# A change to a kernel

A Trainium2 kernel in raw Bass. Each change is traced through the code before it is run; then its result is given, and at the end why.

## The inputs

From the reference program:

~~~python
D_MODEL = 1024
BATCH = 1
SEQ = 512
DEPTH = 2
CHUNK = 64
Q_BLOCK = 128
EPS = 1e-6
MLA_HEADS = 6
MLA_Q_RANK = 256
MLA_KV_RANK = 128
MLA_NOPE = 64
MLA_ROPE = 32
MLA_V = 64
ROPE_THETA = 10000.0
DIFF_HEADS = 6
DIFF_QK = 32
DIFF_V = 2 * DIFF_QK
CH_HEADS = 4
CH_HD = 64
CH_LEFT = 8
CH_BAND = (CH_LEFT + 1) * CHUNK
REL_MAX = 256
N_REL = REL_MAX + CHUNK
MLA_WIDTH = MLA_HEADS * MLA_V
DIFF_WIDTH = DIFF_HEADS * DIFF_V
CH_WIDTH = CH_HEADS * CH_HD
MIX_WIDTH = MLA_WIDTH + DIFF_WIDTH + CH_WIDTH
IN_MLA = MLA_Q_RANK + MLA_KV_RANK + MLA_ROPE
IN_DIFF = 2 * DIFF_HEADS * 2 * DIFF_QK + DIFF_HEADS * DIFF_V
IN_CH = 3 * CH_WIDTH
IN_WIDTH = IN_MLA + IN_DIFF + IN_CH
D_FF = 2816
CONV_W = 3
DEPTH_2 = 1
N_HEADS_ATTN = 8
HEAD_DIM = 64
D_ATTN = N_HEADS_ATTN * HEAD_DIM
D_SSM = D_MODEL // 2
SSM_GROUP = 16
N_SSM_GROUPS = D_SSM // SSM_GROUP
SSM_STATE = 64
DT_MIN = 1e-3
DT_MAX = 1e-1
N_EXPERT_GROUPS = 4
EXPERTS_PER_GROUP = 8
TOP_K = 2
D_EXPERT = D_MODEL // 4
def setup_inputs(seed=0):
    out = dict(first_inputs(seed))
    for name, value in second_inputs(seed + 1).items():
        if name != "x":
            out[name + "_2"] = value
    return out
def setup_inputs(seed=0):
    import zlib
    import numpy as np
    out = dict(_drawn_inputs(seed))
    spreads = {}
    factors = {'mla_q_norm': 3.001,
     'mla_kv_norm': 2.957,
     'diff_norm': 3.172,
     'mla_out_norm': 2.887,
     'chunk_out_norm': 4.49,
     'norm_mix_g_2': 2.827,
     'q_norm_g_2': 7.855,
     'k_norm_g_2': 5.667,
     'ssm_A_re_2': 64.0,
     'ssm_B_im_2': 2.765,
     'ssm_C_re_2': 2.673,
     'b_router_group_2': 29.057,
     'b_router_expert_2': 8.0,
     'ssm_C_im_2': 2.835,
     'norm_ffn_g_2': 3.905}
    for name, (base, spread) in spreads.items():
        noise = np.random.default_rng([zlib.crc32(name.encode()), seed]).standard_normal(out[name].shape)
        drawn = base * np.exp(spread * noise) if base else spread * noise
        out[name] = __import__('jax').numpy.asarray(drawn.astype(out[name].dtype))
    for name, factor in factors.items():
        out[name] = (out[name] * factor).astype(out[name].dtype)
    return out
~~~

## The kernel

This version passes the check below. Parts that the changes do not touch are left out, as marked.

~~~python
import math
from contextlib import ExitStack
import concourse.bass as bass
from concourse import mybir
F32 = mybir.dt.float32
F32R = mybir.dt.float32r
I32 = mybir.dt.int32
ALU = mybir.AluOpType
ACT = mybir.ActivationFunctionType
AX_X = mybir.AxisListType.X
P = 128
T = 512
D = 1024
KD = D // P
NQ = T // P
# ... lines 16 to 21 left out
JF = D_FF // P
MLA_SCALE = (NOPE + ROPE) ** -0.5
DIFF_SCALE = DIFF_QK ** -0.5
CH_SCALE = CH_HD ** -0.5
MASKED = -1e30
VCOLS = DIFF_H * DIFF_V + CH_H * CH_HD
SLOT = 2 * KD * P
RING = 3
FEATURE_BLOCKS = 7
TOKEN_BLOCKS = 3
BLOCKS_PROJ = FEATURE_BLOCKS + TOKEN_BLOCKS
BLOCKS_MLA = 2
BLOCKS_OUT = 4
BLOCKS_FFN_IN = JF
BLOCKS_FFN_OUT = 2 * KD
BLOCK_MLA = BLOCKS_PROJ
BLOCK_OUT = BLOCK_MLA + BLOCKS_MLA
BLOCK_FFN_IN = BLOCK_OUT + BLOCKS_OUT
BLOCK_FFN_OUT = BLOCK_FFN_IN + BLOCKS_FFN_IN
LAYER_BLOCKS = BLOCK_FFN_OUT + BLOCKS_FFN_OUT
assert LAYER_BLOCKS % RING == 0
BODY = 2 * RING
OUT_BUFFER = [n % 3 if n < BLOCKS_FFN_OUT - 2 else n % 2 for n in range(BLOCKS_FFN_OUT)]
ACTS_FIRST = 19
SPLIT_FFN = BLOCKS_PROJ + BLOCKS_OUT
SPLIT_OUT = SPLIT_FFN + JF
SPLITS = SPLIT_OUT + BLOCKS_FFN_OUT
# ... lines 49 to 62 left out
CON = {}
# ... lines 64 to 73 left out
TILE_OF_PAIR = (3, 4, 5, 6, 7, 0, 1, 2)
FIRST_CHUNK = DIFF_H * NQ
FIRST_MLA = FIRST_CHUNK + CH_H * NQ
PBLOCKS = []
# ... lines 78 to 83 left out
HEADS = MLA_H + DIFF_H + CH_H
NMAPS = len(MAPS)
NPB = len(PBLOCKS)
assert NPB == HEADS * NQ
PAIR = 2 * NQ
PAIRS = HEADS // 2
# ... lines 90 to 96 left out
VALUE_LAG = LAG + 2
LAG2 = 3
VALUE_LAG2 = LAG2 + 2
SMALL = [(name, h) for h in range(MLA_H) for name in ("uq", "uk")] + [("uv", tc) for tc in range(NQ)]
# ... lines 101 to 106 stand in the diff
    for t in range(NPB + VALUE_LAG + NQ):
        ahead = t | 1 if t < FIRST_MLA else t
        while scored < NMAPS and (t >= NPB or scored <= max(PBLOCKS[min(ahead, NPB - 1)][3])):
            order.append(("scores", scored))
            scored += 1
        pair, kc = divmod(t - VALUE_LAG - PAIR + 1, PAIR)
        if 0 <= pair < PAIRS and kc < NQ:
            order.append(("heads", pair, kc))
        if LAG <= t < NPB + LAG:
# ... lines 116 to 128 stand in the diff
    out += [("ffn_half", 0), ("ffn_half", 1), ("ffn_out", 0), ("ffn_out", 1)]
    out += [(name, m) for m in range(2, KD) for name in ("ffn_half", "ffn_out")]
# ... lines 131 to 133 left out
PLACE = {name: n + 1 for n, name in enumerate(LAYER_OUT)}
# ... lines 135 to 142 left out
def done(l, *name):
    return l * PER_LAYER + (PER_LAYER + PLACE[name])
# ... lines 145 to 167 left out
SSM = D // 2
SG, SC, SN = 32, 16, 64
ST = SG * SN // P
SPC = 2 * SC
# ... lines 172 to 221 left out
def attention2_order():
    order = []
# ... lines 224 to 284 left out
OUT_NORM_TILES = [(3, 4), (4, 5), (5, 6), (6, 8), (0, 3)]
PLAIN = 2
SPLIT_ORDER = tuple(range(PLAIN, KD)) + tuple(range(PLAIN))
TILE_ORDER = (SPLIT_ORDER, TILE_OF_PAIR, SPLIT_ORDER)
assert TILE_OF_PAIR == tuple(k for lo, hi in OUT_NORM_TILES for k in range(lo, hi))
def build(nc, a, out):
    with ExitStack() as ctx:
        def sb(name, shape, dt=F32):
            return ctx.enter_context(nc.sbuf_tensor(name, shape, dt))
        def sem(name):
            return ctx.enter_context(nc.semaphore(name))
        def second_names(*parts):
            with ExitStack() as place:
                return [place.enter_context(nc.sbuf_tensor(name, shape, dt)) for name, shape, dt in parts]
        x = sb("x", [P, KD, T])
        w_low, ring = [None] * RING, [None] * RING
# ... lines 301 to 310 left out
        gdiff = sb("gdiff", [P, 3])
# ... lines 312 to 316 left out
        (h_low,) = second_names(("h_low", [P, KD, T], F32R))
        h = sb("h", [P, KD, T])
        (w_low[0],) = second_names(("w_low0", [P, SLOT], F32R))
        ring[0] = sb("ring0", [P, SLOT])
        (experts,) = second_names(("experts", [P, EXPERT_SLOTS * EXPERT_WORDS], F32))
        w_high = second_names(("before_w_high", [P, 6 * T], F32), *[(f"w_high{n}", [P, SLOT], F32R) for n in range(2)])[1:]
        spare_high, _, tmp_high = second_names(("spare_high", [P, CH_H, T], F32R), ("between_highs", [P, 10 * T], F32),
                                             ("tmp_high", [P, 2, T], F32R))
        w2_first = second_names(*[(f"w2_first{n}", [P, SLOT], F32R) for n in range(2)])
# ... lines 326 to 328 left out
        trig = extra[:, 4 * T:5 * T]
        pos_i = extra[:, 5 * T:6 * T].bitcast(I32)
# ... lines 331 to 336 stand in the diff
        act_low, _, act_high_first = second_names(
            ("act_low", [P, JF, T], F32R), ("between", [P, 6 * T], F32), ("act_high_first", [P, IN_WORK, T], F32R))
        tail = second_names(("before_tail", [P, 44 * T - 2 * NQ * P - 256], F32), ("tail", [P, 2 * NQ * P + 256], F32))[1]
        work = sb("work", [P, 22 * 1024])
        used = [0]
        def part(words):
            used[0] += words
            assert used[0] <= 22 * 1024
            return work[:, used[0] - words:used[0]]
# ... lines 346 to 352 left out
        pt = [x[:, NQ * n:NQ * (n + 1), :] for n in range(2)]
        pt += [part(NQ * T).rearrange("p (c t) -> p c t", c=NQ) for _ in range(2)]
# ... lines 355 to 365 stand in the diff
        s5r, s5cr, s5ci, s5nci, s5ang, s5sc, s5a, s5b, s5den, s5t = (
            s5[:, 0, :], s5[:, 1, :], s5[:, 2, :], s5[:, 3, :], s5[:, 4:6, :], s5[:, 6:8, :], s5[:, 8:10, :],
            s5[:, 10:12, :], s5[:, 12, :], s5[:, 13:15, :])
        vpow = sb("vpow", [P, 9, 2, ST])
        (wf_split,) = second_names(("wf_split", [P, 2, KD * FH], F32R))
        sb("wf_place", [P, 2, KD * FH])
        cmix_high = second_names(*[(f"cmix_high{n}", [P, T], F32R) for n in range(2)])
        cmix = [sb(f"cmix{n}", [P, ST * SPC]) for n in range(2)]
        (rt_high,) = second_names(("rt_high", [P, 2, T], F32R))
        rt = sb("rt", [P, 9, NQ, NE])
        act_high = [act_high_first[:, n, :] for n in range(IN_WORK)] + [spare_high[:, n, :] for n in range(CH_H)]
        act_high += [tmp_high[:, n, :] for n in range(2)] + [v[:] for v in cmix_high] + [rt_high[:, n, :] for n in range(2)]
        act_high += [rstd_high[:]] + [h_high[:, n, :] for n in range(JF - EARLY)]
        sum_tiles = [work[:, (JF + 1 + n) * T:(JF + 2 + n) * T] for n in range(5)]
        table_tmp = [work[:, (41 + n) * T:(42 + n) * T] for n in range(3)]
        both_gains = s5[:, 17, 0:KD]
        joint_gains = s5[:, 18, 0:KD]
        eps_squared = s5[:, 19, 0:1]
        late_square = work[:, 28 * T - 5 * T // 2:28 * T - T // 2]
        assert (EARLY_EXPERTS * EXPERT_WORDS + KD * 2 * DE) - (4 + 1 + 1 + EXTRA_PROBS) * T - P * NQ * (NQ + 1) // 2 == 28 * T - 5 * T // 2
        def square_tiles(i, part=0):
            if i == FFN2:
                return late_square[:, 0:T], (late_square[:, T:2 * T], rstd[:, 0, :])
            if part:
                return rstd[:, 0, :], (sum_tiles[3], sum_tiles[4])
            return sum_tiles[0], (sum_tiles[1], sum_tiles[2])
        used[0] = 0
        qa = part(FH * T).rearrange("p (h t) -> p h t", h=FH)
        ka = part(FH * T).rearrange("p (h t) -> p h t", h=FH)
        va = part(NQ * FH * FD).rearrange("p (c v) -> p c v", c=NQ)
# ... lines 396 to 453 left out
        bank = [ctx.enter_context(nc.psum_tensor(f"bank{b}", [P, T], F32)) for b in range(8)]
        def c(name, n=None):
            lo, hi = CON[name]
            return con[:, lo:hi] if n is None else con[:, lo + n:lo + n + 1]
        def c2(name, n=None):
            lo, hi = CON2[name]
            return con2[:, lo:hi] if n is None else con2[:, lo + n:lo + n + 1]
        def g(name, n):
            lo = PAR[name][0]
            return par[:, lo + n:lo + n + 1]
        pe_done = sem("pe_done")
# ... lines 465 to 475 left out
        arrived = [sem(f"arrived{s}") for s in range(RING)]
# ... lines 477 to 488 left out
        token_out = sem("token_out")
# ... lines 490 to 500 left out
        second_scaled = sem("second_scaled")
        mixed_maps = sem("mixed_maps")
# ... lines 503 to 508 stand in the diff
        x_added = sem("x_added")
        h_rounded = sem("h_rounded")
        h_split = sem("h_split")
        w_rounded = sem("w_rounded")
        w_split = sem("w_split")
# ... lines 514 to 597 left out
        def _(sp):
# ... lines 599 to 610 left out
            for l in range(LAYERS):
# ... lines 612 to 638 left out
                with sp.Fori(1, JF // RING) as r:
                    for s in range(RING):
                        sp.wait_ge(pe_done, r * (2 * RING) + (done(l, "ffn_in", s, 1) - 2 * RING))
                        slot = (BLOCK_FFN_IN + s) % RING
# ... lines 643 to 734 left out
        def _(pe):
            order = []
            def finish(ins, *name):
                order.append(name)
                return ins.then_inc(pe_done, 1)
            def weights(l, n):
                pe.wait_ge(arrived[n % RING], l * (LAYER_BLOCKS // RING * 16) + 16 * (n // RING + 1))
                return ring[n % RING]
            def keep_busy(dst, count):
                for _ in range(count):
                    pe.matmul(dst[:], c("ones"), con[:, 0:T], start=True, stop=True)
            def norm_sum(i, dst, *name, part=0, idle=None):
# ... lines 747 to 752 left out
                finish(pe.matmul(dst[:], c("ones"), pair[(KD - 1) % 2], start=False, stop=True), *name)
            pe.sem_inc(pe_done, PER_LAYER)
            pe.wait_ge(con_in, 16)
            for l in range(LAYERS):
                if l:
                    norm_sum(l * 2, bank[7], "norm", 0, idle=bank[6])
                else:
                    for k in range(KD):
                        pe.wait_ge(squares, squares_at(0, k))
# ... lines 762 to 780 stand in the diff
                        pe.wait_ge(normed, l * (2 * KD) + (norm * KD + k + 1))
                        for s in range(2):
                            ins = pe.matmul(bank[s][:], w[:, (k * 2 + s) * P:(k * 2 + s + 1) * P], h[:, k, :], start=k == 0, stop=False)
                    finish(ins, "plain", norm)
                    pe.wait_ge(w_split, l * SPLITS + (n0 + 1))
                    for k in range(PLAIN, KD):
                        pe.wait_ge(h_split, l * (3 * KD) + (i * KD + k - PLAIN + 1))
                        for s in range(2):
                            ins = three(bank[s][:], w_high[0], w_low[n % RING], slice((k * 2 + s) * P, (k * 2 + s + 1) * P), k, k)
                            if k == KD - 1:
                                finish(ins, *names[s])
                def wait_plain(i, p):
                    if p >= KD - PLAIN:
                        pe.wait_ge(h_split, l * (3 * KD) + (i * KD + p + 1))
                first_two_plain(0, 0, 0, 0, [("feature", 0), ("feature", 1)])
                for n in range(1, FEATURE_BLOCKS):
                    pe.wait_ge(w_split, l * SPLITS + (n + 1))
# ... lines 798 to 813 left out
                def token_tile(b, tc):
# ... lines 815 to 818 left out
                    if tc == 0:
                        pe.wait_ge(w_split, l * SPLITS + (n + 1))
                    if t >= 2:
                        pe.wait_ge(token_out, l * (4 * NQ) + (t - 1))
# ... lines 823 to 829 left out
                def up_tile(name, n):
                    if name == "uq":
                        w = weights(l, BLOCK_MLA)
                        pe.wait_ge(token_out, l * (4 * NQ) + TOKEN_BLOCKS * NQ)
# ... lines 834 to 843 left out
                    else:
                        w = weights(l, BLOCK_MLA + 1)
                        pe.wait_ge(uq_out, l * (2 * MLA_H) + 2 * MLA_H)
                        pe.wait_ge(token_out, l * (4 * NQ) + TOKEN_BLOCKS * NQ + n)
# ... lines 848 to 850 left out
                for name in attention_order():
                    step, n = name[0], name[1]
                    if step == "scores":
# ... lines 854 to 866 left out
                        elif kind == "diff":
# ... lines 868 to 874 left out
                        finish(ins, "scores", n)
                    elif step == "token":
# ... lines 877 to 882 stand in the diff
                            pe.wait_ge(turned, l * NPB + (n - 1))
                        else:
# ... lines 885 to 887 left out
                        else:
                            pe.wait_ge(scaled, l * (NPB - DIFF_H * NQ) + (n - FIRST_CHUNK + 1))
# ... lines 890 to 893 left out
                    else:
                        kind, kc = PBLOCKS[PAIR * n][0], name[2]
                        o = bank[5]
                        if kc == 0:
                            pe.wait_ge(turned, l * NPB + PAIR * (n + 1))
                            pe.wait_ge(token_out, l * (4 * NQ) + (4 * NQ if kind == "mla" else TOKEN_BLOCKS * NQ))
                            if n:
                                pe.wait_ge(head_out, l * PAIRS + n)
                        v_all, first = (vm, DIFF_H + CH_H) if kind == "mla" else (vt, 0)
                        for s_ in range(2):
                            at = (2 * n + s_ - first) * MLA_V
# ... lines 905 to 918 stand in the diff
                        m = 2 * b + s
# ... lines 920 to 926 stand in the diff
                def ffn_in(slot, j, jj, used_up):
                    par_ = jj % 2
                    pe.wait_ge(w_split, j + (l * SPLITS + (SPLIT_FFN + 1)))
                    for s in range(2):
                        if used_up is not None:
                            pe.wait_ge(conv_done, used_up + s)
                        for p, k in enumerate(SPLIT_ORDER):
                            if isinstance(j, int) and j == 1 and s == 0:
                                wait_plain(2, p)
                            ins = three(bank[2 * par_ + s][:], w_high[par_], w_low[slot], slice((k * 2 + s) * P, (k * 2 + s + 1) * P), k, p)
# ... lines 937 to 950 left out
                def ffn_out(m, lo, hi):
                    n = 2 * m + lo // (JF // 2)
                    high, low = w_high[OUT_BUFFER[n]], w_low[(BLOCK_FFN_OUT + n) % RING]
                    dst = bank[4 + m % 2][:]
                    pe.wait_ge(w_split, l * SPLITS + (SPLIT_OUT + n + 1))
# ... lines 956 to 971 left out
                for m in range(2, KD):
                    pe.wait_ge(x_added, l * (2 * KD) + (KD + m - 1))
# ... lines 974 to 980 left out
            def weights2(n):
                pe.wait_ge(arrived[n % RING], RING0 + 16 * (n // RING + 1))
# ... lines 983 to 987 left out
            pe.wait_ge(w_split, U_SPLIT)
            for k in range(KD):
                pe.wait_ge(h_split, H2_SPLITS + k + 1)
# ... lines 991 to 994 left out
            def mid_tile(i):
                name, n = MID_TILES[i][0], B2_MID + i // 2
                high, low = mid_high[i // 2 % 2], w_low[n % RING]
                dst = bank[i % 2]
                if i % 2 == 0:
                    pe.wait_ge(w_split, MID_SPLIT + i // 2)
# ... lines 1001 to 1098 left out
            for name in attention2_order():
                step, n = name[0], name[1]
# ... lines 1101 to 1292 left out
        def _(pool):
# ... lines 1294 to 1317 left out
            def power_table(st):
                def step(ins):
# ... lines 1320 to 1425 left out
        def _(act):
            def root(i):
                act.activation(rstd[:, 0, :], bank[7][:], ACT.Ln, scale=1.0 / D, bias=c("eps")).then_inc(logs, 1)
                act.wait_ge(logs, i + 1)
                act.activation(rstd[:, 1, :], rstd[:, 0, :], ACT.Exp, scale=-0.5).then_inc(rstd_ready, 1)
# ... lines 1431 to 1438 left out
            for k in range(KD):
                act.wait_ge(x_in[k * X_PARTS // KD], 16)
                act.activation(h[:, k, :], x[:, k, :], ACT.Square).then_inc(squares, 1)
            for l in range(LAYERS):
                def round_weights(n, par_, words=SLOT, lo=0, at=l):
                    act.wait_ge(arrived[n % RING], at * (LAYER_BLOCKS // RING * 16) + 16 * (n // RING + 1))
                    act.activation(w_high[par_][:, lo:words], ring[n % RING][:, lo:words], ACT.Copy).then_inc(w_rounded, 1)
# ... lines 1446 to 1450 left out
                for k in TILE_ORDER[0]:
                    act.wait_ge(normed, l * (2 * KD) + (k + 1))
                    act.activation(h_high[:, k, :], h[:, k, :], ACT.Copy).then_inc(h_rounded, 1)
                act.wait_ge(lam_step, l * 5 + 2)
                act.activation(lam[:, 2:4], lam[:, 0:2], ACT.Exp).then_inc(lam_exp, 1)
                if l == 0:
                    act.wait_ge(con2_in, 16)
                    act.activation(s5[:, 15, :], c2("log_dt"), ACT.Exp).then_inc(s5_act, 1)
                for t in range(14):
                    if l == 0 and t == 3:
                        act.wait_ge(s5_step, 2)
                        act.activation(s5r, s5a[:, 0, :], ACT.Exp).then_inc(s5_act, 1)
# ... lines 1463 to 1468 left out
                    if t < 3:
                        act.activation(cqkv[:, t, :], bank[t % 4][:], ACT.Copy).then_inc(feature_out, 1)
                    elif t == 3:
                        act.wait_ge(roped, l * (MLA_H + 2) + 1)
                        act.activation(stat[:, 0, 0:1], c("eps"), ACT.Copy).then_inc(feature_out, 1)
                        act.wait_ge(feature_out, l * 14 + 3)
                        for k in range(3):
                            act.activation(sq3[:, k, :], cqkv[:, k, :], ACT.Square).then_inc(mla_squares, 1)
                    else:
                        scale = 1.0 if 7 <= t < 10 or t >= 12 else (c("diff_q", t - 4) if t < 7 else CH_SCALE)
                        dst = {4: 0, 5: 1, 6: 2, 7: 3, 8: 4, 9: 5, 10: 6, 11: 7, 12: 8, 13: 9}[t]
                        act.activation(qk[:, dst, :], bank[t % 4][:], ACT.Copy, scale=scale).then_inc(feature_out, 1)
                    if t % 2 and t < 13:
                        round_weights((t + 3) // 2, (t + 3) // 2 % 2)
                def mla_roots():
                    act.wait_ge(pe_done, done(l, "sum_q", 0))
                    act.activation(tmp[2][:], bank[4][:], ACT.Ln, scale=1.0 / Q_RANK, bias=c("eps")).then_inc(mla_logs, 1)
                    act.wait_ge(pe_done, done(l, "sum_kv", 0))
                    act.activation(tmp[3][:], bank[3][:], ACT.Ln, scale=1.0 / KV_RANK, bias=c("eps")).then_inc(mla_logs, 1)
                    act.wait_ge(mla_logs, l * 2 + 2)
                    act.activation(tmp[2][:], tmp[2][:], ACT.Exp, scale=-0.5).then_inc(mla_rstd, 1)
                    act.activation(tmp[3][:], tmp[3][:], ACT.Exp, scale=-0.5).then_inc(mla_rstd, 1)
                def up_copy(name, n):
                    act.wait_ge(pe_done, done(l, name, n))
                    if name == "uq":
                        act.activation(qm[0:NOPE, n, :], bank[6][0:NOPE, :], ACT.Copy, scale=MLA_SCALE).then_inc(uq_out, 1)
                    else:
                        act.activation(km[0:NOPE, n, :], bank[6][0:NOPE, :], ACT.Copy).then_inc(uq_out, 1)
                def turn(t):
                    kind, hd, i, maps = PBLOCKS[t]
                    act.wait_ge(pe_done, done(l, "turn", t))
                    pair = t // PAIR
                    if t == 0 and l:
                        act.wait_ge(x_parked, 16 * l)
                    if t == PAIR:
                        act.wait_ge(pe_done, done(l, "token", TOKEN_BLOCKS - 1, NQ - 1))
                    if t % PAIR == 0 and pair >= 2:
                        act.wait_ge(pe_done, done(l, "heads", pair - 2, NQ - 1))
# ... lines 1507 to 1512 stand in the diff
                    t = PBLOCK_OF[u]
                    if u == PBLOCKS[t][3][0] and BETWEEN.get(t - 1, ("",))[0] in ("uq", "uk"):
                        up_copy(*BETWEEN[t - 1])
                    act.wait_ge(maxed, l * NMAPS + (u + 1))
                    act.activation(probs[u % PBUF][:, 0:nk], probs[u % PBUF][:, 0:nk], ACT.Exp, bias=stat[:, 0, u:u + 1],
                                   scale=-1.0, accum_out=rsum[:, u:u + 1]).then_inc(exped, 1)
                    if u < PBLOCKS[t][3][-1]:
                        continue
                    if t == 0:
                        round_weights(FEATURE_BLOCKS + 1, (FEATURE_BLOCKS + 1) % 2)
                    elif t == 2:
                        mla_roots()
# ... lines 1525 to 1530 stand in the diff
                        turn(copied)
# ... lines 1532 to 1555 stand in the diff
                        round_weights(BLOCK_OUT + m // 2 + 2, m // 2 % 2, lo=PLAIN * 2 * P if m == 5 else 0)
                    act.wait_ge(x_added, l * (2 * KD) + (m + 1))
                    square(l * 2 + 1, m)
                round_weights(BLOCK_FFN_IN + 1, 1)
                act.wait_ge(pe_done, done(l, "norm", 1))
                root(l * 2 + 1)
                def conv_tap(j, par_, ready, free):
                    for s in range(2):
# ... lines 1564 to 1566 left out
                        act.activation(conv[2 * par_ + s], bank[2 * par_ + s][:], ACT.Identity,
                                       scale=conv_g(2, s, j), bias=conv_g(3, s, j)).then_inc(conv_base, 1)
# ... lines 1569 to 1576 left out
                for p, k in enumerate(TILE_ORDER[2]):
                    act.wait_ge(normed, l * (2 * KD) + (KD + k + 1))
                    act.activation(h_high[:, k, :], h[:, k, :], ACT.Copy).then_inc(h_rounded, 1)
                words = block_words(BLOCK_FFN_OUT)
                def round_acts(lo, hi):
                    for n in range(lo, hi):
                        act.wait_ge(ffn_act, l * JF + (n + 1))
                        act.activation(act_high[n], act_ff[:, n, :], ACT.Copy).then_inc(act_rounded, 1)
# ... lines 1585 to 1605 left out
                if l + 1 == LAYERS:
                    act.wait_ge(s5_step, S5_STEPS)
                    act.activation(joint_gains, joint_gains, ACT.Ln, bias=c("eps")).then_inc(s5_act, 1)
                    act.wait_ge(s5_act, 4)
                    act.activation(joint_gains, joint_gains, ACT.Exp, scale=0.5).then_inc(s5_act, 1)
                    act.wait_ge(s5_act, 5)
                for m in range(KD):
# ... lines 1613 to 1626 left out
                    act.wait_ge(x_added, l * (2 * KD) + (KD + m + 1))
# ... lines 1628 to 1640 left out
            act.activation(sum_tiles[1], bank[7][:], ACT.Ln, scale=1.0 / D, bias=c("eps")).then_inc(final_log, 1)
# ... lines 1642 to 1740 left out
            for u in range(FH * NQ):
                nk = (u % NQ + 1) * P
                act.wait_ge(maxed2, u + 1)
                act.activation(probs2[:, u % PBUF2, 0:nk], probs2[:, u % PBUF2, 0:nk], ACT.Exp, bias=stat[:, 0, u:u + 1],
                               scale=-1.0, accum_out=rsum[:, u:u + 1]).then_inc(exped2, 1)
# ... lines 1746 to 1810 left out
        def _(dve):
            step = [0]
# ... lines 1813 to 1895 left out
                s5_do(dve.tensor_tensor(eps_squared, c("eps"), c("eps"), ALU.mult))
                s5_do(dve.tensor_tensor(joint_gains, c("final_norm"), c("final_norm"), ALU.mult))
                assert made[0] == S5_STEPS
            for l in range(LAYERS):
                def lower(slot, par_, words, count, lo=0):
                    dve.wait_ge(w_rounded, count)
                    dve.tensor_tensor(w_low[slot][:, lo:words], ring[slot][:, lo:words], w_high[par_][:, lo:words],
                                      ALU.subtract).then_inc(w_split, 1)
                def lower_proj(n, l=l):
                    lower(n % RING, n % 2, block_words(n), l * SPLITS + (n + 1), PLAIN * 2 * P if n == 0 and l < LAYERS else 0)
                def lower_tile(i, p):
                    k = TILE_ORDER[i][p]
                    dve.wait_ge(h_rounded, l * (3 * KD) + (i * KD + p + 1))
                    dve.tensor_tensor(h_low[:, k, :], h[:, k, :], h_high[:, k, :], ALU.subtract).then_inc(h_split, 1)
                def normalise_and_split(norm, i, gain):
                    dve.wait_ge(rstd_ready, l * 2 + (norm + 1))
                    for k in range(KD + 2):
                        if k < KD:
                            dve.scalar_tensor_tensor(h[:, k, :], x[:, k, :], gain(k), rstd[:, 1, :], ALU.mult, ALU.mult)\
                               .then_inc(normed, 1)
                        if k > PLAIN + 1:
                            lower_tile(i, k - 2 - PLAIN)
                    dve.wait_ge(pe_done, done(l, "plain", norm))
                    for p in range(KD - PLAIN, KD):
                        lower_tile(i, p)
# ... lines 1921 to 1933 left out
                dve.tensor_tensor(lam[:, 4:5], lam[:, 3:4], lam[:, 2:3], ALU.subtract).then_inc(lam_step, 1)
                dve.wait_ge(lam_step, l * 5 + 3)
                dve.tensor_tensor(lam[:, 5:6], lam[:, 4:5], g("lam_init", 0), ALU.subtract).then_inc(lam_step, 1)
                lo = PAR["diff_norm"][0]
                dve.tensor_scalar(gdiff[:], par[:, lo:lo + 3], g("one_minus_lam_init", 0), None, ALU.mult).then_inc(lam_step, 1)
# ... lines 1939 to 1963 left out
                def normalise_cqkv():
                    for k in range(3):
                        dve.wait_ge(mla_rstd, l * 2 + (1 if k < 2 else 2))
                        gain = g("q_norm", k) if k < 2 else g("kv_norm", 0)
                        dve.scalar_tensor_tensor(cqkv[:, k, :], cqkv[:, k, :], gain, tmp[2 if k < 2 else 3][:], ALU.mult, ALU.mult)\
                           .then_inc(mla_normed, 1)
                def token_evac(b, tc):
                    nw = block_words(FEATURE_BLOCKS + b) // KD
                    dve.wait_ge(pe_done, done(l, "token", b, tc))
                    dve.tensor_copy(vt[:, tc, b * 256:b * 256 + nw], bank[5 + (b * NQ + tc) % 2][:, 0:nw]).then_inc(token_out, 1)
                def up_evac(name, n):
# ... lines 1975 to 1977 left out
                    else:
                        dve.tensor_copy(vm[:, n, :], bank[6][:, 0:MLA_H * MLA_V]).then_inc(token_out, 1)
                def head_evac(n):
                    dve.wait_ge(pe_done, done(l, "heads", n, NQ - 1))
                    dve.tensor_copy(h[:, TILE_OF_PAIR[n], :], bank[5][:]).then_inc(head_out, 1)
# ... lines 1983 to 1987 left out
                def mix_maps(t):
# ... lines 1989 to 1994 left out
                    dve.wait_ge(inv_step, l * NPB + (t + 1))
                    dve.wait_ge(second_scaled, l * (DIFF_H * NQ) + (t + 1))
                    dve.scalar_tensor_tensor(p0, p0, stat[:, 1, u:u + 1], p1, ALU.mult, ALU.add).then_inc(mixed_maps, 1)
                def biased_minimum(u):
# ... lines 1999 to 2015 left out
                                  "chunk": (rel[:, hd % CH_H, T - nk:T], -1.0)}[kind]
                    dve.tensor_tensor_reduce(dst, near, s, unit, 3.0e38, ALU.add, ALU.min, stat[:, 0, u:u + 1])\
# ... lines 2018 to 2023 stand in the diff
                    if name in ("uq", "uv"):
                        up_evac(name, n)
# ... lines 2026 to 2031 left out
                    elif t == 4:
# ... lines 2033 to 2041 left out
                    while combined < first - 2:
                        mix_maps(combined)
# ... lines 2044 to 2076 stand in the diff
                        add_square(l * 2 + 1, m - 1)
                    if m == 5:
# ... lines 2079 to 2109 left out
                def lower_acts(lo, hi):
                    for n in range(lo, hi):
                        dve.wait_ge(act_rounded, l * JF + (n + 1))
                        dve.tensor_tensor(act_low[:, n, :], act_ff[:, n, :], act_high[n], ALU.subtract).then_inc(act_split, 1)
# ... lines 2114 to 2129 left out
                for m in range(KD):
# ... lines 2131 to 2137 left out
                    dve.tensor_tensor(x[:, m, :], x[:, m, :], bank[4 + m % 2][:], ALU.add).then_inc(x_added, 1)
# ... lines 2139 to 2148 left out
                dve.wait_ge(x_added, l * (2 * KD) + 2 * KD)
                dve.memset(lam[:, 7:8], 0.0).then_inc(layer_end, 1)
            def lower_block(n, high, at):
                dve.wait_ge(w_rounded, at)
# ... lines 2153 to 2162 left out
            at, slot = 2 * ST * SPC, B2_S % RING
# ... lines 2164 to 2256 left out
            def normalise_qk(t, s_):
                dst = qa if t < 4 else ka
                gain = s5[:, 16, 0:1] if t < 4 else c2("k_gain")
# ... lines 2260 to 2464 left out
            r_do(dve.tensor_scalar(pad[:], c2("index")[:, 0:LISTS], float(2 * T + 1), c2("spare"), ALU.add, ALU.mult))
# ... lines 2466 to 2524 left out
HEAD_EVAC = VALUE_LAG + PAIR + NQ
# ... lines 2526 to 2532 left out
def layout(inputs):
# ... lines 2534 to 2537 left out
    def tiles(w, cols):
# ... lines 2539 to 2573 left out
    for name, src in (("attn_norm", "attn_norm"), ("ffn_norm", "ffn_norm"), ("q_norm", "mla_q_norm"), ("kv_norm", "mla_kv_norm"),
                      ("mla_out", "mla_out_norm"), ("diff_norm", "diff_norm"), ("chunk_out", "chunk_out_norm"),
                      ("conv_b", "ffn_conv_b")):
# ... lines 2577 to 2607 left out
    a["w_out"] = np.stack([tiles(w[:, 256 * n:256 * n + 256], 256) for w in arr("w_out") for n in range(BLOCKS_OUT)])
# ... lines 2609 to 2642 left out
    at, takes = np.array(QUAD_AT + [LISTS - 1])[quad], np.array(SINGLES + [0])[quad]
# ... lines 2644 to 2649 left out
    order = np.r_[ucol:ucol + SSM, 0:fcol]
# ... lines 2651 to 2655 left out
    for gi in range(SG):
        st, half_ = divmod(gi, 2)
        ch0, n0 = gi % 8 * SC, half_ * SN
# ... lines 2659 to 2688 left out
~~~

## The check

Each version is built for the chip and then run in the instruction-level simulator with its race detector on. The run must end, and the outputs must be finite and agree with the reference within bounds. A version can fail by a data race, a semaphore race, a deadlock, NaN or inf, wrong values, a read of memory that it has not written, or a refusal by the build. The simulator fills memory that was never written with NaN and refuses most reads of bytes that still belong to an earlier tile.

## Change 1, to the kernel above

~~~diff
--- before.py
+++ after.py
@@ -101,6 +101,14 @@
 BETWEEN = {n - 1: ("token", n // NQ, n % NQ) for n in range(TOKEN_BLOCKS * NQ)}
 BETWEEN.update({13 + 2 * n: name for n, name in enumerate(SMALL)})
 assert 13 + 2 * SMALL.index(("uq", MLA_H - 1)) < FIRST_MLA - 4 and TOKEN_BLOCKS * NQ < 13
+OUT_NORM_AT = {46: 0, 48: 1, 50: 2, 57: 3}
+LOGS_AT = {47: 0, 49: 1, 51: 2, 58: 3}
+ROOTS_AT = {48: 0, 50: 1, 52: 2, 59: 3}
+SQUARES_OUT_AT = {41: 0, 42: 1, 43: 2, 46: 3, 53: 4, 61: 5}
+NORMALISE_AT = {50: (0,), 52: (1,), 54: (2,), 61: (3,), 62: (4,)}
+HIGH_OUT_AT = {53: 0, 54: 1, 56: 2, 62: 3, 63: 4}
+LOW_OUT_AT = {55: 0, 57: 1, 59: 2}
+W_OUT_PARTS = {54: 0, 56: 1, 58: 2, 60: 3}
 def attention_order():
     order = [BETWEEN[-1]]
     scored = 0
@@ -116,13 +124,15 @@
             order.append(("turn", t - LAG))
         if t in BETWEEN:
             order.append(BETWEEN[t])
+        if t in OUT_NORM_AT:
+            order.append(("out_norm", OUT_NORM_AT[t]))
     return order
 def layer_outputs():
     out = [("norm", 0), ("plain", 0)]
     out += [("feature", t) for t in range(2 * FEATURE_BLOCKS)]
     out += [("sum_q", 0), ("sum_kv", 0)]
     out += attention_order()
-    out += [("out_norm", n) for n in range(5)]
+    out += [("out_norm", 4)]
     out += [("w_out", m) for m in range(KD)]
     out += [("norm", 1), ("plain", 1)]
     out += [("ffn_in", j, s) for j in range(JF) for s in range(2)]
@@ -331,6 +341,7 @@
         tmp = [extra[:, (2 + EXTRA_PROBS + n) * T:(3 + EXTRA_PROBS + n) * T] for n in range(4)]
         dist = extra[:, (6 + EXTRA_PROBS) * T:]
         h_high = second_names(("before_h_high", [P, H_HIGH_AT * T], F32), ("h_high", [P, KD, T], F32R))[1]
+        o_high = second_names(("before_o_high", [P, 25 * T], F32), ("o_high", [P, KD, T], F32R))[1]
         h2_high, *mid_high, _, us_split, ys_split, mixed_both = second_names(
             ("h2_high", [P, KD, T], F32R), ("mid_high0", [P, SLOT], F32R), ("mid_high1", [P, SLOT], F32R), ("before_us", [P, 4 * T], F32),
             ("us_split", [P, SLOT], F32R), ("ys_split", [P, SLOT], F32R), ("mixed_both", [P, 2 * KD, T], F32R))
@@ -355,11 +366,11 @@
         sq3 = vm.rearrange("p c v -> p (c v)").rearrange("p (c t) -> p c t", c=3)
         rope_tmp = [pos_i.bitcast(F32), rstd[:, 0, :]]
         qkm = work[:, 0:2 * MLA_H * T]
-        osq = work[:, 0:KD * T].rearrange("p (c t) -> p c t", c=KD)
+        osq = [work[:, (18 + n) * T:(19 + n) * T] for n in range(6)]
         act_ff = work[:, 0:JF * T].rearrange("p (c t) -> p c t", c=JF)
         conv = [work[:, (JF + n) * T:(JF + n + 1) * T] for n in range(4)]
         sil = [work[:, (JF + 4 + n) * T:(JF + 5 + n) * T] for n in range(2)]
-        orst = [work[:, (KD + n) * T:(KD + n + 1) * T] for n in range(5)]
+        orst = [work[:, (24 + n) * T:(25 + n) * T] for n in range(4)] + [osq[0]]
         powers = [work[:, (41 + n) * T:(42 + n) * T] for n in range(2)]
         power_tmp = [work[:, 43 * T:43 * T + T // 2], work[:, 43 * T + T // 2:44 * T]]
         s5 = sb("s5", [P, 20, ST])
@@ -503,6 +514,8 @@
         turned = sem("turned")
         head_out = sem("head_out")
         out_squares = sem("out_squares")
+        out_step = sem("out_step")
+        last_square = sem("last_square")
         out_logs = sem("out_logs")
         out_rstd = sem("out_rstd")
         out_normed = sem("out_normed")
@@ -762,19 +775,29 @@
                         ins = pe.matmul(bank[7][:], c("ones"), h[:, k, :], start=k == 0, stop=k == KD - 1)
                     finish(ins, "norm", 0)
                 keep_busy(bank[6], 2 if l else 3)
-                def three(dst, high, low, at, k, p=None):
+                def three(dst, high, low, at, k, p=None, tiles=h_high):
                     p = k if p is None else p
-                    pe.matmul(dst, high[:, at], h_high[:, k, :], start=p == 0, stop=False)
+                    pe.matmul(dst, high[:, at], tiles[:, k, :], start=p == 0, stop=False)
                     pe.matmul(dst, high[:, at], h_low[:, k, :], start=False, stop=False)
-                    return pe.matmul(dst, low[:, at], h_high[:, k, :], start=False, stop=p == KD - 1)
-                def first_two(i, n0, slot, names, b0=0):
-                    pe.wait_ge(w_split, l * SPLITS + (n0 + 1))
-                    for p, k in enumerate(TILE_ORDER[i]):
-                        pe.wait_ge(h_split, l * (3 * KD) + (i * KD + p + 1))
+                    return pe.matmul(dst, low[:, at], tiles[:, k, :], start=False, stop=p == KD - 1)
+                def out_norm(n):
+                    pe.wait_ge(out_squares, l * 5 + (n + 1))
+                    if n:
+                        pe.wait_ge(out_logs, l * 5 + n)
+                    else:
+                        pe.wait_ge(token_out, l * (4 * NQ) + 4 * NQ)
+                    finish(pe.matmul(bank[6][:], c("block64") if n < 3 else c("ones"), osq[n], start=True, stop=True), "out_norm", n)
+                def first_out():
+                    pe.wait_ge(w_split, l * SPLITS + (BLOCKS_PROJ + 1))
+                    for p, k in enumerate(TILE_ORDER[1]):
+                        pe.wait_ge(h_split, l * (3 * KD) + (KD + p + 1))
+                        if p == 2:
+                            out_norm(4)
                         for s in range(2):
-                            ins = three(bank[b0 + s][:], w_high[0], w_low[slot], slice((k * 2 + s) * P, (k * 2 + s + 1) * P), k, p)
+                            ins = three(bank[s][:], w_high[0], w_low[BLOCK_OUT % RING], slice((k * 2 + s) * P, (k * 2 + s + 1) * P),
+                                        k, p, o_high)
                             if p == KD - 1:
-                                finish(ins, *names[s])
+                                finish(ins, "w_out", s)
                 def first_two_plain(norm, i, n, n0, names):
                     w = weights(l, n)
                     for k in range(PLAIN):
@@ -877,6 +900,8 @@
                         token_tile(*name[1:])
                     elif step in ("uq", "uk", "uv"):
                         up_tile(*name)
+                    elif step == "out_norm":
+                        out_norm(n)
                     elif step == "turn":
                         kind, hd, i, maps = PBLOCKS[n]
                         if n >= 2:
@@ -905,14 +930,7 @@
                             ins = pe.matmul(o[64 * s_:64 * s_ + 64, kc * P:T], v_all[:, kc, at:at + MLA_V],
                                             pt[n % 2 * 2 + s_][:, kc, kc * P:T], start=kc == 0, stop=kc == NQ - 1)
                         finish(ins, "heads", n, kc)
-                for n, (lo, hi) in enumerate(OUT_NORM_TILES):
-                    for k in range(lo, hi):
-                        pe.wait_ge(out_squares, l * KD + (TILE_OF_PAIR.index(k) + 1))
-                        ins = pe.matmul(bank[n][:], c("block64") if hi == lo + 1 else c("ones"), osq[:, k, :],
-                                        start=k == lo, stop=k == hi - 1)
-                    finish(ins, "out_norm", n)
-                keep_busy(bank[7], 6)
-                first_two(1, BLOCKS_PROJ, BLOCK_OUT % RING, [("w_out", 0), ("w_out", 1)], 5)
+                first_out()
                 for b in range(1, BLOCKS_OUT):
                     pe.wait_ge(w_split, l * SPLITS + (BLOCKS_PROJ + b + 1))
                     for s in range(2):
@@ -920,7 +938,7 @@
                         pe.wait_ge(x_added, l * (2 * KD) + (m - 1))
                         for k in range(KD):
                             ins = three(bank[5 + m % 2][:], w_high[b % 2], w_low[(BLOCK_OUT + b) % RING],
-                                        slice((k * 2 + s) * P, (k * 2 + s + 1) * P), k)
+                                        slice((k * 2 + s) * P, (k * 2 + s + 1) * P), k, tiles=o_high)
                         finish(ins, "w_out", m)
                 norm_sum(l * 2 + 1, bank[7], "norm", 1, idle=bank[4])
                 keep_busy(bank[4], 2)
@@ -1507,6 +1525,26 @@
                     act.activation(pt[pair % 2 * 2 + hd % 2][:, 0:i + 1, i * P:(i + 1) * P],
                                    bank[3 + t % 2][:, 0:(i + 1) * P].rearrange("p (c q) -> p c q", q=P),
                                    ACT.Copy).then_inc(turned, 1)
+                def out_log(n):
+                    lo, hi = OUT_NORM_TILES[n]
+                    width = 64 if hi == lo + 1 else (hi - lo) * P
+                    act.wait_ge(pe_done, done(l, "out_norm", n))
+                    act.activation(orst[n][:], bank[6][:], ACT.Ln, scale=1.0 / width, bias=c("eps")).then_inc(out_logs, 1)
+                def out_root(n):
+                    act.wait_ge(out_logs, l * 5 + (n + 1))
+                    act.activation(orst[n][:], orst[n][:], ACT.Exp, scale=-0.5).then_inc(out_rstd, 1)
+                def out_high(p):
+                    if p == 0:
+                        act.wait_ge(pe_done, done(l, "heads", 4, NQ - 1))
+                    act.wait_ge(out_normed, l * KD + (p + 1))
+                    act.activation(o_high[:, TILE_OF_PAIR[p], :], h[:, TILE_OF_PAIR[p], :], ACT.Copy).then_inc(h_rounded, 1)
+                def round_w_out_part(n):
+                    lo, hi = n * T, (n + 1) * T
+                    if n == 0:
+                        act.wait_ge(arrived[BLOCK_OUT % RING], l * (LAYER_BLOCKS // RING * 16) + 16 * (BLOCK_OUT // RING + 1))
+                    ins = act.activation(w_high[0][:, lo:hi], ring[BLOCK_OUT % RING][:, lo:hi], ACT.Copy)
+                    if hi == SLOT:
+                        ins.then_inc(w_rounded, 1)
                 copied = 0
                 for u, (kind, hd, m, i) in enumerate(MAPS):
                     nk = (i + 1) * P
@@ -1525,6 +1563,14 @@
                     elif t == 4:
                         act.wait_ge(pe_done, done(l, *last_use(FEATURE_BLOCKS)))
                         round_weights(BLOCKS_PROJ - 1, (BLOCKS_PROJ - 1) % 2, block_words(BLOCKS_PROJ - 1))
+                    if t in LOGS_AT:
+                        out_log(LOGS_AT[t])
+                    if t in ROOTS_AT:
+                        out_root(ROOTS_AT[t])
+                    if t in W_OUT_PARTS:
+                        round_w_out_part(W_OUT_PARTS[t])
+                    if t in HIGH_OUT_AT:
+                        out_high(HIGH_OUT_AT[t])
                     if kind == "diff" and t % 2 == 0:
                         continue
                     while copied < t - LAG + (3 if kind == "diff" else 2):
@@ -1532,24 +1578,13 @@
                         copied += 1
                 for t in range(copied, NPB):
                     turn(t)
-                round_weights(BLOCK_OUT, 0)
-                for n, k in enumerate(TILE_OF_PAIR):
-                    if n == 0:
-                        act.wait_ge(pe_done, done(l, "heads", PAIRS - 1, NQ - 1))
-                    act.wait_ge(head_out, l * PAIRS + (n + 1))
-                    act.activation(osq[:, k, :], h[:, k, :], ACT.Square).then_inc(out_squares, 1)
-                for n, (lo, hi) in enumerate(OUT_NORM_TILES):
-                    act.wait_ge(pe_done, done(l, "out_norm", n))
-                    width = 64 if hi == lo + 1 else (hi - lo) * P
-                    act.activation(orst[n][:], bank[n][:], ACT.Ln, scale=1.0 / width, bias=c("eps")).then_inc(out_logs, 1)
-                for n in range(5):
-                    act.wait_ge(out_logs, l * 5 + (n + 1))
-                    act.activation(orst[n][:], orst[n][:], ACT.Exp, scale=-0.5).then_inc(out_rstd, 1)
-                for p, k in enumerate(TILE_ORDER[1]):
-                    act.wait_ge(out_normed, l * KD + (p + 1))
-                    act.activation(h_high[:, k, :], h[:, k, :], ACT.Copy).then_inc(h_rounded, 1)
-                    if p == 1:
-                        round_weights(BLOCK_OUT + 1, 1)
+                act.wait_ge(pe_done, done(l, "heads", PAIRS - 1, NQ - 1))
+                act.activation(osq[1], bank[5][:], ACT.Square).then_inc(last_square, 1)
+                round_weights(BLOCK_OUT + 1, 1)
+                out_log(4)
+                out_root(4)
+                for p in range(5, KD):
+                    out_high(p)
                 for m in range(KD):
                     if m in (1, 3, 5):
                         act.wait_ge(pe_done, done(l, "w_out", m))
@@ -2018,6 +2053,30 @@
                        .then_inc(maxed, 1)
                 def lower_w_out(b):
                     lower((BLOCK_OUT + b) % RING, b % 2, SLOT, l * SPLITS + (BLOCKS_PROJ + b + 1))
+                def square_out(n):
+                    src = h[:, TILE_OF_PAIR[n], :]
+                    if n < PAIRS - 1:
+                        dve.wait_ge(head_out, l * PAIRS + (n + 1))
+                    if n < 3:
+                        dve.tensor_tensor(osq[n], src, src, ALU.mult).then_inc(out_squares, 1)
+                    elif n in (3, 5):
+                        dve.tensor_tensor(osq[3 if n == 3 else 4], src, src, ALU.mult).then_inc(out_step, 1)
+                    elif n == PAIRS - 1:
+                        dve.wait_ge(last_square, l + 1)
+                        dve.wait_ge(out_step, l * 5 + 5)
+                        dve.tensor_tensor(osq[4], osq[4], osq[1], ALU.add).then_inc(out_squares, 1)
+                    else:
+                        at = l * 5 + (2 if n == 4 else 4)
+                        dve.tensor_tensor(osq[5], src, src, ALU.mult).then_inc(out_step, 1)
+                        dve.wait_ge(out_step, at)
+                        group = osq[3 if n == 4 else 4]
+                        dve.tensor_tensor(group, group, osq[5], ALU.add).then_inc(out_squares if n == 4 else out_step, 1)
+                def normalise_out(p):
+                    k = TILE_OF_PAIR[p]
+                    n = [k in range(lo, hi) for lo, hi in OUT_NORM_TILES].index(True)
+                    dve.wait_ge(out_rstd, l * 5 + (n + 1))
+                    gain = g("mla_out", k) if k < 3 else (gdiff[:, k - 3:k - 2] if k < 6 else g("chunk_out", k - 6))
+                    dve.scalar_tensor_tensor(h[:, k, :], h[:, k, :], gain, orst[n][:], ALU.mult, ALU.mult).then_inc(out_normed, 1)
                 inverted = combined = 0
                 for t, (kind, _, _, maps) in enumerate(PBLOCKS):
                     name, n, *rest = BETWEEN.get(t - 1, ("", 0))
@@ -2044,33 +2103,36 @@
                         combined += 1
                     if t >= HEAD_EVAC and (t - HEAD_EVAC) % PAIR < t + 1 - first:
                         head_evac((t - HEAD_EVAC) // PAIR)
+                    if t in SQUARES_OUT_AT:
+                        square_out(SQUARES_OUT_AT[t])
+                    for p in NORMALISE_AT.get(t, ()):
+                        normalise_out(p)
+                    if t in LOW_OUT_AT:
+                        lower_tile(1, LOW_OUT_AT[t])
                 while inverted < NPB:
                     invert_sums(inverted)
                     inverted += 1
-                for n in range((NPB - 1 - HEAD_EVAC) // PAIR + 1, PAIRS):
-                    head_evac(n)
+                lower_tile(1, 3)
+                lower_tile(1, 4)
+                head_evac(6)
+                lower_w_out(0)
+                square_out(6)
+                head_evac(7)
+                square_out(7)
+                lower_w_out(1)
                 def lower_in(j, jj):
                     n = BLOCK_FFN_IN + jj
                     lower(n % RING, jj % 2, SLOT, j + (l * SPLITS + (SPLIT_FFN + 1)),
                           PLAIN * 2 * P if isinstance(j, int) and j == 0 else 0)
-                lower_w_out(0)
-                for n, (lo, hi) in enumerate(OUT_NORM_TILES):
-                    dve.wait_ge(out_rstd, l * 5 + (n + 1))
-                    for k in range(lo, hi):
-                        p = TILE_OF_PAIR.index(k)
-                        gain = g("mla_out", k) if k < 3 else (gdiff[:, k - 3:k - 2] if k < 6 else g("chunk_out", k - 6))
-                        dve.scalar_tensor_tensor(h[:, k, :], h[:, k, :], gain, orst[n][:], ALU.mult, ALU.mult)\
-                           .then_inc(out_normed, 1)
-                        if p >= 2:
-                            lower_tile(1, p - 2)
-                lower_tile(1, KD - 2)
-                lower_tile(1, KD - 1)
-                lower_w_out(1)
+                for p in range(5, KD):
+                    normalise_out(p)
+                for p in range(5, KD):
+                    lower_tile(1, p)
                 for m in range(KD):
                     dve.wait_ge(pe_done, done(l, "w_out", m))
                     if m == 0:
                         dve.wait_ge(x_home, l * 16 + 16)
-                    dve.tensor_tensor(x[:, m, :], x[:, m, :], bank[5 + m % 2][:], ALU.add).then_inc(x_added, 1)
+                    dve.tensor_tensor(x[:, m, :], x[:, m, :], bank[m if m < 2 else 5 + m % 2][:], ALU.add).then_inc(x_added, 1)
                     if m in (1, 3):
                         lower_w_out(m // 2 + 2)
                     if m >= 2:
~~~

### Trace

1. The diff in order.
- Tables place out_norm, log, root, square, normalise, high and low steps inside attention at t = 41 to 63. `layer_outputs` keeps only ("out_norm", 4) after the loop.
- `o_high` is an F32R view 25T into the space `work` takes next, so work 25T..33T.
- `osq` becomes six tiles at 18T..24T. `orst` becomes 24T..28T plus `osq[0]`.
- New semaphores are `out_step` and `last_square`.
- PE: `three` takes `tiles`; `out_norm` uses bank 6; `first_out` uses banks 0 and 1; later w_out tiles read `o_high`.
- ACT: `out_log`, `out_root`, `out_high`, `round_w_out_part`; the tail squares bank 5 directly.
- DVE: `square_out`, `normalise_out`, an interleaved `lower_tile(1, p)`, a reordered tail, and the x add from bank m for m < 2.

2. Sizes. NQ = 4, PAIR = 8, PAIRS = 8, NPB = 64, FIRST_CHUNK = 24, FIRST_MLA = 40. Pairs 0-2 are diff, 3-4 chunk, 5-7 mla. `work` is 44T.

3. Do the square counts agree? `out_squares` rises at n = 0, 1, 2, 4 and 7, giving 5 per layer; PE waits for l*5 + n + 1. `out_step` goes n=3: 1, n=4: 2 (waits 2), n=5: 3, n=6: 4 (waits 4), its add: 5, n=7 waits 5. The counts agree, and each wait needs every increment so far on that engine.

4. Can the interleaving deadlock? out_norm(0) sits at PE t=46, after square_out(0) at DVE t=41 and after the last uv evacuation (BETWEEN key 43, evacuated at t=44). ACT logs it at 47, roots at 48, and DVE normalises at 50. out_norm(3) at 57 needs square_out(4) at 53; log 58, root 59, normalise 61. out_high(0) at ACT 53 needs DVE 50 and heads 4. Each consumer trails its producer. LAG's value is left out, but the hard-coded tail head_evac(6) and head_evac(7) fit the removed range for LAG from 2 to 9. No cycle appears.

5. Bank 6: out_norm(n) waits for `out_logs` l*5 + n, so ACT has read the previous sum; n = 0 waits for `token_out` 4*NQ. Banks 0 and 1 for w_out 0 and 1: DVE's last score reads precede the low tiles that `h_split` announces. Both close on these waits.

6. `orst` against `o_high`: orst[1..3] are 25T, 26T, 27T, which are o_high[0..2]. Those are p = 5, 6, 7, and `out_high(p)` waits for `out_normed` p + 1. The DVE reads of orst[1], orst[2] and orst[3] (p = 1 to 4) come earlier on that engine and complete by that count. orst[4] is osq[0], last read by out_norm(0), long before out_norm(4). The overlap is safe.

7. w_out weights: `round_w_out_part` runs four 512-word pieces, and SLOT = 2*8*128 = 2048. Only n = 3 has hi == SLOT and increments `w_rounded` once. ACT is FIFO, so `lower_w_out(0)` gets its single expected count. The placement after t = 4's rounding keeps the count order.

8. Which high part does the low part use? ACT now writes `act.activation(o_high[:, TILE_OF_PAIR[p], :], h[...], ACT.Copy)`. PE multiplies `tiles[:, k, :]` = o_high and `h_low[:, k, :]`. The printed `lower_tile` reads `dve.tensor_tensor(h_low[:, k, :], h[:, k, :], h_high[:, k, :], ALU.subtract)`. Is it altered? The hunk offset is +35 after the ACT tail (1532 to 1578, then 24 lines becoming 13) and still +35 at 2018 to 2053, so nothing between them changed. For i = 1 the subtraction therefore uses `h_high`, which nothing writes with these tiles any more.

9. Could `h_high` be the same bytes as `o_high`? H_HIGH_AT is left out. PE reads h_high all through ffn_in while ACT writes conv[3] at 25T and DVE/ACT use sil at 26T and 27T, which o_high covers. So h_high cannot start at 25T. The w_out sum becomes W*(o_high + h - stale), a gross error in every w_out output.

10. What lies under h_high? `turn` has `if t == PAIR: act.wait_ge(pe_done, done(l, "token", TOKEN_BLOCKS - 1, NQ - 1))`. Turn 8 is the first write into pt[2..3], and the last token tile is the last reader of the attention h_high. This wait points to h_high sharing bytes with pt[2..3]. Tentative placement: 12T of q/k, 3T cqkv, 10T qk, 5T vt and 3T vm give 33T, so pt[2..3] is 33T..41T; `powers` begins at 41T. That puts h_high at 33T as well, an inference.

11. With that placement, lower_tile(1,3) reads k = 6 at 39T, which is pt[3] chunk 2; lower_tile(1,4) reads k = 7 at 40T, chunk 3. ACT's turn(62) writes pt[3][:, 0:3, 256:384] and turn(63) writes pt[3][:, 0:4, 384:512]. DVE's wait is on `h_rounded` from out_high(3) and out_high(4), at ACT t = 62 and 63, ahead of turn(63). turn(63) depends on PE turn 63 and hence on the sums inverted before lower_tile(1,3). No printed line orders the read against those writes in either direction. The earlier ones (t = 55, 57, 59) read tiles rewritten only after later `maxed` counts, so they are ordered.

12. Bank 5 in the tail. ACT: `act.wait_ge(pe_done, done(l, "heads", PAIRS - 1, NQ - 1))`, then `act.activation(osq[1], bank[5][:], ACT.Square)`. DVE: head_evac(7) waits for the same pe_done value and copies `bank[5][:]`. `last_square` is waited for only in square_out(7), after the copy. Both read all 128 partitions of bank 5 with nothing between them. The Trainium skill's page "PSUM — Partial Sum Buffer" says that two different engines on one bank and quadrant collide, ScalarE read with VectorE read included. In the earlier kernel ACT squared from h after `head_out`, which kept ACT off bank 5; that wait went with the removed block.

13. Reuse after it: w_out m = 2 writes bank 5 after `x_added` 1, which is behind DVE's wait on `last_square`, so the PE write itself is ordered.

14. Weighing. Two unordered pairs arise at the end of layer 0's attention: the shared bank 5 read, visible outright, and the DVE read of stale h_high against ACT's turn writes, resting on an inferred layout. Wrong w_out values are certain, but they would show only in the final comparison. A race report is expected first; wrong values are the runner-up if read-read sharing is tolerated and the layout differs.

Verdict before the run: it fails with a data race (chance of passing: 3 in 100).

### Result

The version read memory that it had not written, or went out of bounds.

~~~text
RuntimeError: Attempt to read data for sbuf tensor h_high (id: 40) accessed memory that's potentially conflicting with
  - work (line 303, 
~~~

## Trying a fix

Step 8 found it: the refused read of h_high (id 40) is `lower_tile` with i = 1, over bytes written as work; the message is cut after "line 303,". It must subtract o_high. Step 12's bank 5 read waits for head_out; square_tiles leaves work 25T, o_high tile 0.

~~~diff
--- before.py
+++ after.py
@@ -400,5 +400,5 @@
             if part:
                 return rstd[:, 0, :], (sum_tiles[3], sum_tiles[4])
-            return sum_tiles[0], (sum_tiles[1], sum_tiles[2])
+            return sum_tiles[0], (sum_tiles[1], osq[1] if i < 2 * LAYERS and i % 2 else sum_tiles[2])
         used[0] = 0
         qa = part(FH * T).rearrange("p (h t) -> p h t", h=FH)
@@ -1579,5 +1579,5 @@
                 for t in range(copied, NPB):
                     turn(t)
-                act.wait_ge(pe_done, done(l, "heads", PAIRS - 1, NQ - 1))
+                act.wait_ge(head_out, l * PAIRS + PAIRS)
                 act.activation(osq[1], bank[5][:], ACT.Square).then_inc(last_square, 1)
                 round_weights(BLOCK_OUT + 1, 1)
@@ -1942,5 +1942,6 @@
                     k = TILE_ORDER[i][p]
                     dve.wait_ge(h_rounded, l * (3 * KD) + (i * KD + p + 1))
-                    dve.tensor_tensor(h_low[:, k, :], h[:, k, :], h_high[:, k, :], ALU.subtract).then_inc(h_split, 1)
+                    high = o_high if i == 1 else h_high
+                    dve.tensor_tensor(h_low[:, k, :], h[:, k, :], high[:, k, :], ALU.subtract).then_inc(h_split, 1)
                 def normalise_and_split(norm, i, gain):
                     dve.wait_ge(rstd_ready, l * 2 + (norm + 1))
~~~

Both halves of each w_out tile now come from o_high. Squares after w_out likely alternate over the pair; sum_tiles[2], 25T, is o_high[0], still read by later tiles, so osq[1] at 19T, idle by then, replaces it. Waiting for head_out closes no cycle: head_evac(7) precedes the wait for last_square. Left-out users of sum_tiles and the left-out order of parts in work remain the main risk; passing is somewhat likelier than not. Chance of passing: 66 in 100.

The patched version passed the check.

The pass confirms that subtracting `o_high` ends the refused read: this cures the fault. It proves neither other hunk alone, and the patched version was not run on a chip. The `osq[1]` hunk guesses at left-out lines for when the square pair is written. The `head_out` wait ends the overlap of ACT's bank 5 square with DVE's copy in `head_evac(7)`. The printed lines show no further reader of the stale view.

## Why change 1 failed

The stated check decides: it refuses most reads of bytes that still belong to another name. Before the change, ACT copied into `h_high[:, k, :]` ahead of the same subtraction; afterwards the wait on `h_rounded` is met by a copy elsewhere.

A chip has no ownership of names. By the code it would subtract stale bytes, likely leftover probabilities among them, and feed a wrong `h_low` into every w_out sum (not run).

The trace in hindsight. Steps 8 and 10 reached the cause. Step 14 then went wrong with "they would show only in the final comparison": it never applied the check's refusal of bytes belonging to another tile. The first such read is likely `lower_tile(1, 0)` at t = 55, before the tail pair that it ranked first.

The failing run likely did not reach step 12's bank 5 pair. In the patched version ACT waits for `head_out` before it squares bank 5, so the two reads are ordered; that this pair would have failed the check is not shown.

Step 6 compared `o_high` only with `orst`. With JF = 22, `sum_tiles[2]` is 25T to 26T, exactly `o_high[:, 0, :]`, which later w_out tiles still read. `square_tiles(1)` hands it out while those tiles run, a likely further fault (not run alone). The patched version hands out `osq[1]`, at 19T, instead.

Step 5 gave a false reason for banks 0 and 1: `h_split` for the first low tiles rises at t = 55, 57 and 59, before DVE's last score reads. Its `w_split` wait suffices to order `first_out` behind those reads, since `lower_w_out(0)` follows the whole DVE loop.

To carry over. When a change redirects a producer to a new aliased view, list every reader of the old view and ask which name last wrote those bytes. Compare the new view's range with every scratch tile in use while it is live.
